# A change to a kernel

A Trainium2 kernel in raw Bass. Each change is traced through the code before it is run; then its result is given, and at the end why.

## The inputs

From the reference program:

~~~python
D_MODEL = 1024
BATCH = 1
SEQ = 256
DEPTH = 1
D_MIX = D_MODEL
ATTN_WIDTH = D_MIX // 2
N_DIFF_HEADS = 4
DIFF_HEAD_DIM = ATTN_WIDTH // (2 * N_DIFF_HEADS)
DIFF_V_DIM = 2 * DIFF_HEAD_DIM
ATTN_QK = N_DIFF_HEADS * 2 * DIFF_HEAD_DIM
POOL_WIDTH = D_MIX - ATTN_WIDTH
POOL_WINDOWS = (2, 4, 8, 16)
N_POOL_GROUPS = len(POOL_WINDOWS)
POOL_GROUP_DIM = POOL_WIDTH // N_POOL_GROUPS
D_IN_PROJ = 2 * ATTN_QK + ATTN_WIDTH + POOL_WIDTH
ROPE_THETA = 500000.0
ROPE_DIM = DIFF_HEAD_DIM // 4
Q_BLOCK = 128
N_EXPERTS = 32
TOP_K = 4
D_EXPERT = D_MODEL
SWIGLU_LIMIT = 7.0
SWIGLU_ALPHA = 1.702
MOE_BLOCK = 128
PLE_DIM = 256
EPS = 1e-6
N_Q_HEADS = 8
N_KV_HEADS = 2
GROUP = N_Q_HEADS // N_KV_HEADS
HEAD_DIM = 64
ROT_DIM = HEAD_DIM // 4
WINDOW = 128
ATTN_BLOCK = 128
ATTN_WIDTH_2 = N_Q_HEADS * HEAD_DIM
KV_WIDTH = N_KV_HEADS * HEAD_DIM
HGRN_HEADS = 4
HGRN_KEY_DIM = 128
HGRN_VAL_DIM = 128
HGRN_KEY_WIDTH = HGRN_HEADS * HGRN_KEY_DIM
HGRN_WIDTH = HGRN_HEADS * HGRN_VAL_DIM
def setup_inputs(seed=0):
    out = dict(first_inputs(seed))
    for name, value in second_inputs(seed + 1).items():
        if name != "x":
            out[name + "_2"] = value
    return out
def setup_inputs(seed=0):
    import zlib
    import numpy as np
    out = dict(_drawn_inputs(seed))
    spreads = {}
    factors = {'lam_k2': 5.372,
     'b_gate': 3.732,
     'b_up': 8.0,
     'b_down': 6.212,
     'ple_gate_norm': 6.747,
     'ple_post_norm': 5.24,
     'norm1_w_2': 4.134,
     'q_norm_w_2': 8.0,
     'k_norm_w_2': 7.299,
     'attn_sinks_2': 200.0,
     'hgrn_lower_bounds_2': 2.836,
     'hgrn_norm_w_2': 20.326,
     'b_router_group_2': 64.0,
     'b_router_expert_2': 64.0,
     'norm2_w_2': 8.0,
     'w_router_group_2': 3.638,
     'w_router_expert_2': 3.527,
     'w_gate_experts_2': 3.305,
     'w_up_experts_2': 3.115,
     'w_down_experts_2': 3.111}
    for name, (base, spread) in spreads.items():
        noise = np.random.default_rng([zlib.crc32(name.encode()), seed]).standard_normal(out[name].shape)
        drawn = base * np.exp(spread * noise) if base else spread * noise
        out[name] = __import__('jax').numpy.asarray(drawn.astype(out[name].dtype))
    for name, factor in factors.items():
        out[name] = (out[name] * factor).astype(out[name].dtype)
    return out
~~~

## The kernel

This version passes the check below. Parts that the changes do not touch are left out, as marked.

~~~python
import math
from contextlib import ExitStack
import numpy as np
import concourse.bass as bass
from concourse import mybir
from concourse.bass import ds
F32 = mybir.dt.float32
I32 = mybir.dt.int32
BF16 = mybir.dt.bfloat16
ALU = mybir.AluOpType
ACT = mybir.ActivationFunctionType
X = mybir.AxisListType.X
P = 128
T = 256
TT = T // P
D = 1024
# ... lines 17 to 19 left out
E = 32
# ... lines 21 to 24 left out
SLOTS = 6
SLOT = 4096
ROPE_THETA = 500000.0
ROT = 16
LEVELS = 7
LAMBDA_INIT = 0.8 - 0.6 * math.exp(-0.3 * 0)
# ... lines 31 to 37 stand in the diff
    sems = {}
    def sem(name):
        if name not in sems:
            sems[name] = ctx.enter_context(nc.semaphore(name))
        return sems[name]
    def sb(name, shape, dt=F32):
        return ctx.enter_context(nc.sbuf_tensor(name, shape, dt))
    with ctx:
        ring = sb("ring", [P, SLOTS, SLOT])
        h = sb("h", [P, TT, D])
        both_x = sb("both_x", [P, 2 * TT * D])
        xs = both_x[:, 0:TT * D].rearrange("p (a n) -> p a n", a=TT)
        xT = both_x[:, TT * D:2 * TT * D].rearrange("p (c t) -> p c t", t=T)
        Z = sb("Z", [P, TT, 4864])
        scr = sb("scr", [P, 9216])
        ps = ctx.enter_context(nc.psum_tensor("ps", [P, 8, 512], F32))
        ident = sb("ident", [P, P])
        zeros = sb("zeros", [P, P])
        ones = sb("ones", [P, P])
        mask_own = sb("mask_own", [P, 2 * P])
        mask_win = sb("mask_win", [P, 2 * P])
        tri = sb("tri", [P, P])
        pair = sb("pair", [P, LEVELS - 1, P // 2])
        iota = sb("iota", [P, CAP])
        sel = sb("sel", [P, E + 1])
        pcol = sb("pcol", [P, 1])
        thr = sb("thr", [P, sum(ROUNDS) - 2])
        gcol = sb("gcol", [P, 5, DC])
        gchunk = sb("gchunk", [P, 4, DC])
        sel2 = sb("sel2", [P, 36])
        freq = sb("freq", [P, ROT // 2])
        posi = sb("posi", [P, 2 * TT], I32)
        posf = sb("posf", [P, 2 * TT])
        ang = sb("ang", [P, 4, 8])
        red = sb("red", [P, 2, 4, 8])
        trig = sb("trig", [P, 2, 4, 8])
        qkw = sb("qkw", [P, 2, 64])
        qkw2 = sb("qkw2", [P, 2, 64])
        lams = sb("lams", [P, 4, 64])
        subln = sb("subln", [P, P])
        brt = sb("brt", [P, E])
        brt2 = sb("brt2", [P, 36])
        sinks = sb("sinks", [P, 8])
# ... lines 81 to 86 stand in the diff
            return ps[:, k, :]
        ss, ms, rt, rstd = (st[:, 2 * k:2 * k + 2] for k in range(4))
        qss, qms, qrt, qrs = (st[:, 8 + 32 * k:40 + 32 * k] for k in range(4))
        lam = st[:, 136:144]
        qkT = scr[:, 0:2048].rearrange("p (g t) -> p g t", t=T)
        sq = scr[:, 0:2048].rearrange("p (a n) -> p a n", a=TT)
# ... lines 93 to 105 left out
        moe = Z[:, 1, :]
        wrt = moe[:, 0:256].rearrange("p (c e) -> p c e", c=DC)
        wrt2 = Z[:, 0, 4096:4608].rearrange("p (c e) -> p c e", c=DC)
        act_g2, act_t2, act_h2 = (Z[:, 0, 4096 + P * k:4096 + P * (k + 1)] for k in range(3))
        xT_flat = xT[:, :, :].rearrange("p c t -> p (c t)")
        parts = (xT_flat[:, 1536:1792], Z[:, 0, 4608:4864])
        STRIPS = (4, 2)
        hT = xs[:, :, :].rearrange("p a n -> p (a n)").rearrange("p (c t) -> p c t", t=T)
# ... lines 114 to 117 left out
        logit = moe[:, 288:360].rearrange("p (a e) -> p a e", a=TT)
        msk, gat, eqs, pre = (moe[:, 360 + 64 * k:424 + 64 * k].rearrange("p (a e) -> p a e", a=TT) for k in range(4))
        rank = moe[:, 616:1128].rearrange("p (a r) -> p a r", a=TT)
        top = moe[:, 1128:1144].rearrange("p (a k) -> p a k", a=TT)
        few = moe[:, 1144:1256]
        one_hot = moe[:, 1256:1384].rearrange("p (a s) -> p a s", a=TT)
        gated = moe[:, 1384:1640].rearrange("p (a n) -> p a n", a=TT)
        back = moe[:, 1640:1896]
        picked = moe[:, 1896:2408]
        hid = moe[:, 2408:2920]
# ... lines 128 to 137 stand in the diff
        X_DVE = {name: n + 1 for n, name in enumerate(("one_hot", "picked", "min", "clip", "prod", "hidden", "gated"))}
        X_ACT = {name: n + 1 for n, name in enumerate(("rows", "sigmoid", "hid", "y"))}
        def cols(name, lo, n):
            src = w[name][0].rearrange("(p c) n -> p c n", p=P)
            return src[:, :, lo:lo + n], src.shape[1], n
# ... lines 143 to 146 left out
        homes = [ring[:, s, :] for s in range(SLOTS)] + [scr[:, 0:SLOT], scr[:, SLOT:2 * SLOT], Z[:, 0, 0:SLOT], both_x[:, :]]
        def slot(s, c, n):
            return homes[s][:, 0:c * n].rearrange("p (c n) -> p c n", c=c)
# ... lines 150 to 153 left out
                  (chunks(W2, 0, 512), 6), (chunks(W2, 512, 256), 8), (chunks(W2, 768, 512), 10),
                  (chunks(W2, 1280, 512), 12), (chunks(W2, 1792, 512), 14), (chunks(W2, 2304, 512), 16),
                  (chunks(W2, 2816, 512), 18), (chunks(W2, 3328, 512), 20), (chunks(W2, 3840, 512), 22),
                  (chunks(W2, 4352, 512), 24), ((w["w_branch_attn_2"][0].rearrange("(k i d) n -> k d i n", k=2, i=4), 4, 1024), 28),
                  (cols("w_branch_hgrn_2", 0, 1024), 32), (cols("w_out_2", 0, 512), 34), (cols("w_out_2", 512, 512), 36)]
# ... lines 159 to 166 stand in the diff
        UPS = ("w_up", "w_up_experts_2")
# ... lines 168 to 187 stand in the diff
                pieces = []
                for name in (GATES[0], UPS[0]):
                    v = src(name, "a (p c) n -> p (a c n)")
                    pieces += [v[:, 0:SLOT], v[:, SLOT:2 * SLOT]]
                v = src(DOWNS[0], "a (j p c) n -> p j (a c n)", j=2)
                pieces += [v[:, 0, :], v[:, 1, :]]
# ... lines 194 to 200 stand in the diff
        AHEAD = ("one_hot", "picked", "rows", "gathered", "turned")
        STEPS = {"act": ["rows", "sigmoid", "back", "hid", "y"], "pe": ["gathered", "turned", "back", "hid", "scattered"]}
        def count(k, q, who, step, p):
            if q[0] == "m":
                before = 0 if k == 0 else E + 1 if step in AHEAD else E
# ... lines 206 to 213 left out
        def stage(eng, k, q, n, name):
            used = sem(f"used{k + 1}" if q[0] == "m" else f"over_used{k}")
            eng.wait_ge(used, n * PER[k] + (LAST[k][name] + 1))
        def middle_full(i):
            s = i % SLOTS
            return full[s], 16 * (1 + IN_FIRST + i // SLOTS + 1)
        p_tok = xT_flat[:, 0:512].rearrange("p (a n) -> p a n", a=TT)
        pT = xT_flat[:, 512:1024].rearrange("p (c t) -> p c t", t=T)
        w_p = xs[:, :, :]
# ... lines 223 to 231 left out
        q_e, k_e = xs[:, 0, :], xs[:, 1, :]
# ... lines 233 to 239 left out
        totals, at = [fg], 0
        for level in range(LEVELS - 1):
            n = T * 4 >> (level + 1)
            totals.append(hq[:, at:at + n])
            at += n
        full = [sem(f"slot_full{s}") for s in range(SLOTS + 4)]
        block = ctx.enter_context(nc.Block())
        @block.sync
        def _(sp):
# ... lines 249 to 251 left out
            for s, (src, c, n) in enumerate(front):
                per = c // FRONT_PIECES[s]
                for part in range(FRONT_PIECES[s]):
                    r = slice(part * per, (part + 1) * per)
                    sp.dma_start(slot(s, c, n)[:, r, :], src[:, r, :]).then_inc(sem("first_half") if s == part == 0 else full[s], 16)
# ... lines 257 to 263 left out
            for k, name in enumerate(("ffn_norm", "norm2_w_2", "ple_gate_norm", "norm1_w_2")):
                late(gchunk[:, k, :], w[name][0].rearrange("(c p) -> p c", p=P))
            for k, name in enumerate(("q_norm_w_2", "k_norm_w_2")):
# ... lines 267 to 275 left out
            def fill_first():
                for i, home, src in expert_loads(0, E - 1, 0):
                    if home < 4:
                        sp.wait_ge(sem("proj"), 2 * home + 2)
                    else:
                        sp.wait_ge(sem("mix_ready"), 4)
                    sp.dma_start(homes[home], src).then_inc(full[home], 16)
                for i, home, src in expert_loads(0, E - 2, 1):
                    if i < 2:
                        sp.wait_ge(sem("out1"), 2 * home - 6)
                    else:
# ... lines 287 to 302 stand in the diff
                        if home < SLOTS:
                            sp.wait_ge(sem("dense2"), last_use[home])
                        else:
# ... lines 306 to 312 stand in the diff
                            sp.wait_ge(sem("used2"), freed_by(i))
                        if at == E - 1 and i > 0:
                            half = SLOT // 2
                            sp.dma_start(homes[home][:, 0:half], src[:, 0:half]).then_inc(sem(f"last_half{i}"), 16)
                            sp.dma_start(homes[home][:, half:SLOT], src[:, half:SLOT]).then_inc(full[home], 16)
                        else:
                            sp.dma_start(homes[home], src).then_inc(full[home], 16)
                for e in range(3, 7):
                    fill_expert(e, e, lambda i: 3 * e + i - (9 if 3 * e + i < 19 else 8))
                with sp.Fori(1, (E - 5) // TRIPLE) as n:
                    for u in range(TRIPLE):
                        fill_expert(n * TRIPLE + (4 + u), 7 + u, lambda i: n * 9 + (3 * (4 + u) + i - 8))
                fill_expert(E - 1, E - 1, lambda i: 3 * (E - 1) + i - 8)
            def fill_leftover(k):
                sp.wait_ge(sem("list"), k + 1)
                n = sp.value_load(lst[0:1, 0:1], min_val=0, max_val=NLIST)
                with sp.If(n > 0):
                    with sp.Fori(0, n) as i:
                        e = sp.value_load(lst[0:1, ds(i + 1, 1)], min_val=0, max_val=E - 1)
                        sp.wait_ge(sem(f"over_used{k}"), i * PER[k])
                        sp.wait_ge(sem(f"used{k + 1}"), PER[k] * E)
                        for i_piece, home, src in expert_loads(k, e, 0):
                            sp.dma_start(homes[home], src).then_inc(sem(f"over_full{k}_{i_piece}"), 16)
                    sp.wait_ge(sem(f"over_used{k}"), n * PER[k])
# ... lines 337 to 343 stand in the diff
                    sp.wait_ge(sem("used1"), last_in_first[s] + 1)
                else:
                    sp.wait_ge(sem("dense2"), middle[i - SLOTS][1])
                if i == ATTN_PIECE:
                    sp.dma_start(slot(s, c, n)[0:64], src[0]).then_inc(sem("attn_half"), 16)
                    sp.dma_start(slot(s, c, n)[64:P], src[1]).then_inc(full[s], 16)
                    continue
                sp.dma_start(slot(s, c, n), src).then_inc(full[s], 16)
            last_use = [max(x[1] for x in middle[s::SLOTS]) for s in range(SLOTS)]
# ... lines 353 to 360 left out
        def _(pool):
# ... lines 362 to 391 left out
            for g, win in enumerate((2, 4, 8, 16)):
# ... lines 393 to 412 left out
            for part in range(3):
                for i, name in enumerate(("b_gate", "b_up")):
# ... lines 415 to 445 left out
        def _(act):
            def load(dst, src, name="small_loaded"):
                act.dma_start(dst, src, allow_slow_non_contiguous=src.shape[-1] * src.ap[-1][0] != src.shape[-1]).then_inc(sem(name), 16)
            def norm(k, ready):
                for a in range(TT):
                    ready(a)
                    dump = {A_NORM: xs[:, a, :], F_NORM: f_squares[a], N2_NORM: n2_squares[a]}.get(k, squares_out[:, a, :])
# ... lines 453 to 457 left out
            for k, name in enumerate(("positions", "positions_2")):
# ... lines 459 to 463 left out
            for k, name in enumerate(("q_norm", "k_norm")):
                small(qkw[:, k, :], w[name][0].partition_broadcast(P))
            for k, name in enumerate(("lam_q1", "lam_k1", "lam_q2", "lam_k2")):
# ... lines 467 to 521 left out
            def experts(k, ready):
# ... lines 523 to 537 left out
                def sigmoid(q, p, n):
# ... lines 539 to 541 left out
                    else:
                        stage(act, k, q, n, "gate_up")
# ... lines 544 to 551 left out
                def leave_y(q, p, n):
                    stage(act, k, q, n, "down")
                    act.copy(y[:, 0:(512, 256)[k]], bank((7, 5)[k])[:, 0:(512, 256)[k]]).then_inc(done_by(q, "act", "y"), 1)
                def leave_rows(q, p):
                    after(act, k, q, "pe", "gathered", p)
                    act.copy(rows[k], bank(6)[:, 0:(512, 256)[k]]).then_inc(done_by(q, "act", "rows"), 1)
                q = f"m{k}_"
                leave_rows(q, 0)
                if k == 0:
                    def chained(p):
                        sigmoid(q, p, p)
                        leave_back(q, p)
                        leave_rows(q, p + 1)
                        leave_hid(q, p)
                        leave_y(q, p, p)
                    with act.Fori(0, EMB_AT) as p:
                        chained(p)
                    act.wait_ge(sem("p_turned"), 1)
                    act.copy(pT, bank(5).rearrange("p (c t) -> p c t", c=2)).then_inc(sem("p_copied"), 1)
                    for a in range(TT):
                        act.wait_ge(sem("emb_copied"), a + 1)
                        act.activation((Z[:, 0, 3072:4096], xs[:, 1, :])[a], emb[a], ACT.Square,
                                       accum_out=qss[:, a:a + 1]).then_inc(sem("emb_sumsq"), 1)
                    act.wait_ge(sem("mean_sq"), EMB_NTH)
                    act.activation(qrt[:, 0:2], qms[:, 0:2], ACT.Sqrt).then_inc(sem("root"), 1)
                    with act.Fori(EMB_AT, EXTRA_AT) as p:
                        chained(p)
                    p = EXTRA_AT
                    act.wait_ge(sem("x_pe"), X_PE["gathered"])
                    act.copy(rows[0][:, 0:256], bank(6)[:, 0:256]).then_inc(sem("x_act"), 1)
# ... lines 582 to 584 left out
                    act.activation(x_t, x_g, ACT.Sigmoid, scale=1.702).then_inc(sem("x_act"), 1)
                    leave_hid(q, p)
                    act.wait_ge(sem("x_pe"), X_PE["hid"])
                    act.copy(x_hid, bank(6)[:, 0:256]).then_inc(sem("x_act"), 1)
                    act.wait_ge(sem("x_pe"), X_PE["down"])
                    act.copy(y[:, 0:512], bank(7)).then_inc(done_by(q, "act", "y"), 1)
                    leave_rows(q, p + 1)
                    act.wait_ge(sem("used1"), 6 * p + 6)
                    act.copy(x_back, bank(5)[:, 256:512])
                    for t in range(4):
                        r, c = 64 * (t // 2), 256 * (t % 2)
                        last = act.copy(x_y[r:r + 32, c:c + 256], bank(5)[32 * t:32 * (t + 1), 0:256])
                    last.then_inc(sem("x_act"), 1)
                    with act.Fori(EXTRA_AT + 1, E) as p:
                        chained(p)
                else:
                    with act.Fori(0, E - 1) as p:
# ... lines 602 to 613 left out
                with act.If(n > 0):
                    with act.Fori(0, n) as p:
# ... lines 616 to 629 left out
            def leave_gate(b):
                a, n = b // 2, b % 2
                act.wait_ge(sem("dense2"), b + 1)
                act.activation(xs[:, a, 512 * n:512 * (n + 1)], bank(b), ACT.Sigmoid, scale=rstd[:, a:a + 1]).then_inc(sem("ple_gate"), 1)
# ... lines 634 to 660 left out
            act.activation(xs[:, 0, :], hq, ACT.Sigmoid).then_inc(sem("q_sig"), 1)
# ... lines 662 to 668 left out
            for a, sc in enumerate((sA0, sA1)):
# ... lines 670 to 690 left out
        def _(dve):
# ... lines 692 to 697 left out
            def norm(k):
# ... lines 699 to 702 left out
                for a in range(TT):
                    ts(xs[:, a, :], h[:, a, :], rstd[:, a:a + 1], None, ALU.mult).then_inc(sem("norm_xs"), 1)
# ... lines 705 to 716 left out
            def rope(view, which, ngroup):
# ... lines 718 to 723 left out
                for k, (x, y) in enumerate(((t1, cos), (t2, sin), (t2, cos), (t1, sin))):
# ... lines 725 to 745 left out
            for f, shift in enumerate((0.0, 0.25)):
# ... lines 747 to 802 left out
            for a in range(TT):
                dve.wait_ge(sem("pool_y"), a + 1)
                tt(xs[:, a, 512:1024], bank(4 + a), pscale, ALU.mult).then_inc(sem("mix_ready"), 1)
# ... lines 806 to 820 left out
            for a in range(TT):
                tt(xs[:, a, 0:512].rearrange("p (g d) -> p g d", d=P), o[:, 4 * a:4 * a + 4, :],
# ... lines 823 to 839 left out
            def experts(k):
# ... lines 841 to 953 left out
                fits, start, before, first, below = (few[0:E, c:c + 1] for c in (18, 24 if k == 0 else 18, 25, 26, 27))
# ... lines 955 to 969 left out
                if k == 0:
                    step(dve.tensor_copy(few[0:E, 24:26], bank(7)[0:E, 400:402]))
                    dve.wait_ge(sem("listing_dve"), 1)
                    step(stt(out=first, in0=before, scalar=0.0, in1=fits, op0=ALU.is_equal, op1=ALU.mult))
                    step(ts(below, before, 1.0, None, ALU.min))
                    step(tt(start, start, below, ALU.subtract))
                    step(tt(extra, extra, first, ALU.subtract))
# ... lines 977 to 987 left out
                if k == 0:
                    chosen, found = row[:, 33:34], row[:, 34:35]
                    own, gap, place, rank_of = (row[:, c:c + 1] for c in (35, 36, 37, 38))
                    by_place, moved = order_row[:, 0, 0:E + 1], order_row[:, 1, 0:E + 1]
                    step(ts(own, found, -float(E - 1 - EXTRA_AT), float(E - 1 - EXTRA_AT), ALU.mult, ALU.add))
                    step(tt(own, own, chosen, ALU.add))
                    ts(rank_of, own, float(E - NO_RANK), found, ALU.add, ALU.mult)
                    step(ts(gap, own, -1.0, float(E - 1 - EXTRA_AT), ALU.mult, ALU.add))
                    step(ts(place, own, -float(E - 1), None, ALU.add))
                    step(ts(by_place, iota[0:1, 0:E + 1], float(E - 1), -1.0, ALU.min, ALU.mult))
                    step(ts(moved, by_place, place, gap, ALU.is_equal, ALU.mult))
                    step(stt(out=moved, in0=moved, scalar=float(E - 1), in1=by_place, op0=ALU.add, op1=ALU.add))
                    step(dve.tensor_copy(moved[:, EXTRA_AT:EXTRA_AT + 1], own))
# ... lines 1001 to 1009 left out
                if k == 0:
                    dve.wait_ge(sem("list"), 1)
                    def at(p):
                        return dve.value_load(lst[0:1, ds(p + ORDER, 1)], min_val=0, max_val=E - 1)
                    def chained(p):
                        own_e, next_e = at(p), at(p + 1)
                        gate(q, p, own_e, own_e)
                        choose(q, next_e)
                        activate(q, p, p)
                        choose_bias(q, next_e)
                        leave(q, p)
                        gather(q, p + 1)
                    def chained_with_extra(p):
                        def x_done(ins):
                            ins.then_inc(sem("x_dve"), 1)
                        own_e, next_e = at(p), at(p + 1)
# ... lines 1026 to 1033 left out
                        x_done(tt(x_picked.rearrange("p (c j s) -> p c j s", **by_chunk),
# ... lines 1035 to 1039 left out
                        dve.wait_ge(sem("used1"), 6 * p + 4)
                        x_done(ts(x_g, bank(6)[:, 0:256], 7.0, None, ALU.min))
                        x_done(ts(x_h, bank(6)[:, 256:512], 7.0, -7.0, ALU.min, ALU.max))
                        leave(q, p)
                        dve.wait_ge(sem("x_dve"), X_DVE["clip"])
                        x_done(stt(out=x_h, in0=x_h, scalar=1.0, in1=x_g, op0=ALU.add, op1=ALU.mult))
                        dve.wait_ge(sem("x_dve"), X_DVE["prod"])
                        dve.wait_ge(sem("x_act"), X_ACT["sigmoid"])
                        x_done(tt(x_h, x_h, x_t, ALU.mult))
# ... lines 1049 to 1057 left out
                    with dve.Fori(0, EMB_AT) as p:
                        chained(p)
# ... lines 1060 to 1062 left out
                    dve.wait_ge(sem("emb_sumsq"), 2)
# ... lines 1064 to 1069 left out
                    with dve.Fori(EMB_AT, EXTRA_AT) as p:
                        chained(p)
                    chained_with_extra(EXTRA_AT)
                    with dve.Fori(EXTRA_AT + 1, E) as p:
                        chained(p)
                    after(dve, k, q, "dve", "picked", E)
                else:
                    def chained(p, ahead=True):
                        gate(q, p, p, p)
                        if ahead:
                            choose(q, p + 1)
                        activate(q, p, p)
                        if ahead:
                            gather(q, p + 1)
                    with dve.Fori(0, E - 1) as p:
                        chained(p)
                    chained(E - 1, False)
# ... lines 1087 to 1089 left out
                with dve.If(n > 0):
                    with dve.Fori(0, n) as p:
# ... lines 1092 to 1129 left out
            def embed(b):
                dve.wait_ge(sem("ple_gate"), b + 1)
                e = emb[b // 2][:, 512 * (b % 2):512 * (b % 2 + 1)]
                step(tt(e, e, half(xs, b), ALU.mult))
# ... lines 1134 to 1183 left out
            step(tt(hq, hq, xs[:, 0, :], ALU.mult))
# ... lines 1185 to 1199 left out
            for a, sc in enumerate((sA0, sA1)):
# ... lines 1201 to 1210 left out
            def level(k):
# ... lines 1212 to 1214 left out
                whole = totals[k].rearrange("p (b two) -> p b two", two=2)
                n = whole.shape[1]
                if k < LEVELS - 1:
                    dve.tensor_tensor(totals[k + 1], whole[:, :, 0], whole[:, :, 1], ALU.mult).then_inc(sem("total"), 1)
                for v, other in ((q_e, 0), (k_e, 1)):
                    v = split(v, size)[:, :, 1 - other, :]
                    tt(v, v, whole[:, :, other, None].broadcast_to([P, n, size]), ALU.mult).then_inc(sem("level"), 1)
# ... lines 1222 to 1250 left out
            for a, sc in enumerate((sA0, sA1)):
# ... lines 1252 to 1277 left out
            for b in range(4):
# ... lines 1279 to 1281 left out
                tt(xs[:, a, r], bank(b), Z[:, a, 1792 + 512 * n:2304 + 512 * n], ALU.mult).then_inc(sem("branch_a"), 1)
# ... lines 1283 to 1286 left out
            for b in range(4):
# ... lines 1288 to 1292 left out
                tt(xs[:, a, r], xs[:, a, r], t, ALU.add).then_inc(sem("mixed"), 1)
# ... lines 1294 to 1299 left out
        def _(pe):
# ... lines 1301 to 1308 left out
            def project_in(j):
                u, a = j // 2, j % 2
                pe.wait_ge(sem("norm_xT"), 2 * a + 2)
                pe.wait_ge(*((full[u], 16) if j else (sem("first_half"), 16)))
                if j >= 2:
                    pe.wait_ge(sem("z_copied"), j - 1)
                for c in range(DC):
                    if j == 0 and c == DC // 2:
                        pe.wait_ge(full[0], 16)
                    last = pe.matmul(bank(j % 2), xT[:, c, a * P:(a + 1) * P], slot(u, DC, 512)[:, c, :],
# ... lines 1319 to 1374 left out
            def out_half(b, half):
                n, a = b // 2, b % 2
                pe.wait_ge(full[4 + n], 16)
                for c in range(4 * half, 4 * half + 4):
                    last = pe.matmul(bank((4, 5, 0, 1)[b]), xT[:, c, a * P:(a + 1) * P], slot(4 + n, DC, 512)[:, c, :],
# ... lines 1380 to 1383 left out
            for a in range(TT):
                turn_chunks(bank(2 + a), xs[:, a, 512:1024])
# ... lines 1386 to 1402 left out
            for a in range(TT):
                turn_chunks(bank(6 + a), xs[:, a, 0:512])
# ... lines 1405 to 1418 left out
            def experts(k):
# ... lines 1420 to 1465 left out
                def turn_rows(q, p):
                    after(pe, k, q, "act", "rows", p)
                    n = (4, 2)[k]
                    for c in range(n):
                        last = pe.transpose(bank(6)[:, c * P:(c + 1) * P], rows[k][:, c:n * P:n], ident[:, :])
# ... lines 1471 to 1483 left out
                def gate_up_slot(s, where, filled):
                    filled(s)
                    v = slot(where(s), 4, 1024)
# ... lines 1487 to 1490 left out
                def gate_up(q, p, where, filled, freed, second_half=None, between=None):
                    if k == 0:
                        gate_up_bias(q, p)
                        for s in range(4):
                            if s == 2 and between:
                                between()
                            gate_up_slot(s, where, filled).then_inc(freed, 1)
                        return
                    after(pe, k, q, "dve", "picked", p)
                    for s in range(2):
                        if s == 1 and between:
                            between()
                        filled(s)
                        v = slot(where(s), DC, 512)
                        for c in range(DC):
                            if c == DC // 2 and second_half:
                                second_half(s)
                            chunk = 4 * (c % 2) + c // 2
                            for t in range(4):
                                last = pe.matmul(bank(4)[CAP2 * t:CAP2 * (t + 1), P * s:P * (s + 1)],
                                                 picked[:, chunk * CAP2:(chunk + 1) * CAP2], v[:, c, t:512:4],
                                                 start=c == 0, stop=True, skip_group_check=True)
                        last.then_inc(freed, 1)
# ... lines 1514 to 1526 left out
                def down(q, p, where, filled, freed, second_half=None):
                    after(pe, k, q, "act", "hid", p)
                    if k == 1:
                        filled(2)
                        v = slot(where(2), 4, 1024)
                        for j in range(4):
                            if j == 2 and second_half:
                                second_half(2)
                            for t in range(4):
                                last = pe.matmul(bank(5)[CAP2 * t:CAP2 * (t + 1), 0:T], hid[:, CAP2 * j:CAP2 * (j + 1)],
                                                 v[:, j, T * t:T * (t + 1)], start=j == 0, stop=True, skip_group_check=True)
                        last.then_inc(freed, 1)
                        return
                    after(pe, k, q, "dve", "hid", p)
                    for g in range(2):
                        down_slot(g, where, filled).then_inc(freed, 1)
                def down_slot(g, where, filled):
                    filled(4 + g)
                    v = slot(where(4 + g), 4, 1024)
# ... lines 1546 to 1560 left out
                            r = slice(CAP2 * t, CAP2 * (t + 1))
                            last = pe.matmul(bank(t)[:, 256 * a:256 * (a + 1)], back[r, a * P:(a + 1) * P],
                                             y[r, 0:T], start=False, stop=True, skip_group_check=True)
                    last.then_inc(done_by(q, "pe", "scattered"), 1)
                def rest(q, p, where, filled, freed):
                    after(pe, k, q, "act", "back", p)
# ... lines 1567 to 1586 stand in the diff
                pe.wait_ge(sem("listing_dve"), 2 * k + 1)
                if k == 0:
                    pe.wait_ge(sem("gates_copied"), 1)
                width = (2, 1)[k]
                pe.matmul(bank(7)[0:E, 400:400 + width], tri[0:E, 0:E], few[0:E, 17:17 + width], start=True, stop=True)\
                    .then_inc(sem("listing_pe"), 1)
# ... lines 1593 to 1595 left out
                def list_rounds():
                    pe.wait_ge(sem("listing_dve"), 2 * k + 2)
                    row = bank(7)[0:1, 410:445]
                    if k == 0:
                        first = few[0:E, 26:27]
                        pe.matmul(row[:, 33:34], first, pcol[0:E, :], start=True, stop=True)
                        pe.matmul(row[:, 34:35], first, ones[0:E, 0:1], start=True, stop=True)
                    pe.matmul(row[:, 0:1], ones[0:E, 0:1], few[0:E, 17:18], start=True, stop=True)
                    pe.matmul(row[:, 1:17], pcol[0:E, :], few[0:E, 32:48], start=True, stop=True)
# ... lines 1605 to 1612 stand in the diff
                        gather_rows(q, p + 1)
# ... lines 1614 to 1622 stand in the diff
                            for t in range(4):
                                last = pe.matmul(bank(6)[32 * t:32 * (t + 1), out:out + 256], x_picked[:, 32 * chunk:32 * (chunk + 1)],
                                                 v[:, c, t:1024:4], start=False, stop=True, skip_group_check=True)
                        return last
                    def x_bias(i):
                        for t in range(4):
# ... lines 1629 to 1635 stand in the diff
                                last = pe.matmul(bank(6)[32 * j:32 * (j + 1), 0:256].rearrange("p (q c) -> p q c", c=2),
                                                 one_hot[:, a, 0:32], h[:, a, :].rearrange("p (q c) -> p q c", c=DC)[:, :, 2 * j:2 * (j + 1)],
                                                 start=a == 0, stop=a == TT - 1, skip_group_check=True)
                        last.then_inc(sem("x_pe"), 1)
                        gate_up_bias(q, p)
                        gate_up_slot(0, where, filled)
                        pe.wait_ge(sem("x_act"), X_ACT["rows"])
                        for c in range(2):
                            last = pe.transpose(bank(6)[:, c * P:(c + 1) * P], rows[0][:, c:256:2], ident[:, :])
                        last.then_inc(sem("x_pe"), 1)
                        gate_up_slot(1, where, filled).then_inc(sem("x_pe"), 1)
                        pe.wait_ge(sem("x_dve"), X_DVE["picked"])
                        x_bias(0)
                        x_gate_up(0).then_inc(freed, 1)
                        x_gate_up(1).then_inc(freed, 1)
                        gate_up_slot(2, where, filled)
                        x_bias(1)
                        x_gate_up(2).then_inc(freed, 1)
                        gate_up_slot(3, where, filled).then_inc(sem("x_pe"), 1)
                        x_gate_up(3).then_inc(freed, 1)
# ... lines 1656 to 1661 left out
                        down_slot(0, where, filled)
                        pe.wait_ge(sem("x_dve"), X_DVE["hidden"])
                        for j in range(2):
                            last = pe.transpose(bank(6)[:, j * P:(j + 1) * P], x_h[:, j * P:(j + 1) * P], ident[:, :])
                        last.then_inc(sem("x_pe"), 1)
                        down_slot(1, where, filled).then_inc(sem("x_pe"), 1)
# ... lines 1668 to 1673 left out
                        for g in range(2):
                            v = slot(where(4 + g), 4, 1024)
                            for c in range(4):
                                for t in range(4):
                                    last = pe.matmul(bank(5)[32 * t:32 * (t + 1), 0:256], x_hid[:, g * P + 32 * c:g * P + 32 * (c + 1)],
                                                     v[:, c, 256 * t:256 * (t + 1)], start=g == 0 and c == 0, stop=True, skip_group_check=True)
                            last.then_inc(freed, 1)
                            if g == 0:
# ... lines 1682 to 1688 stand in the diff
                                          start=False, stop=True, skip_group_check=True)
                        back_turn(q, p + 1)
                        gather_rows(q, p + 2)
# ... lines 1692 to 1711 stand in the diff
                            last = pe.transpose(bank(5)[:, c * T + a * P:c * T + (a + 1) * P], p_tok[:, a, c:256:2], ident[:, :])
                    last.then_inc(sem("p_turned"), 1)
                    pe.wait_ge(sem("p_copied"), 1)
                    for a in range(TT):
                        if a == 1:
                            pe.wait_ge(sem("emb_copied"), 1)
                        for n in range(2):
                            for c in range(2):
                                last = pe.matmul(bank(4 + n), pT[:, c, a * P:(a + 1) * P], w_p[:, c, 512 * n:512 * (n + 1)],
# ... lines 1721 to 1737 stand in the diff
                        gather_rows(q, p + 1)
# ... lines 1739 to 1751 stand in the diff
                        else:
                            pe.wait_ge(sem(f"last_half{i}"), 16)
                    def second_half(i):
                        if i > 0:
                            whole(i)
                    scatter(q, E - 2)
                    back_turn(q, E - 1)
                    gate_up(q, E - 1, where, first_half, freed, second_half)
                    after(pe, k, q, "act", "back", E - 1)
                    hid_turn(q, E - 1)
                    down(q, E - 1, where, first_half, freed, second_half)
# ... lines 1763 to 1766 left out
                with pe.If(n > 0):
                    with pe.Fori(0, n) as p:
                        def filled(s):
                            pe.wait_ge(sem(f"over_full{k}_{s}"), 16 * (p + 1))
                        freed = sem(f"over_used{k}")
                        def where(i):
                            return place(k, 0, i)
                        gather_rows(q, p)
                        turn_rows(q, p)
                        gate_up(q, p, where, filled, freed)
                        back_turn(q, p)
                        rest(q, p, where, filled, freed)
# ... lines 1779 to 1791 left out
            def ple_gate(b):
# ... lines 1793 to 1795 left out
                v = slot(n, DC, 512)
# ... lines 1797 to 1812 left out
            def project(i, between=None):
# ... lines 1814 to 1820 left out
                v = slot(m % SLOTS, DC, n)
# ... lines 1822 to 1826 left out
                else:
                    for c in range(DC):
                        if c == DC // 2 and between:
                            between()
# ... lines 1831 to 1880 left out
            def products(k):
# ... lines 1882 to 1884 left out
                rows = P if k < LEVELS - 1 else size
                for n in range(4):
                    for a in range(TT):
                        g = n * TT + a
                        last = pe.matmul(bank(2 + k % 2)[0:rows, g * 64:(g + 1) * 64].rearrange("p (b j) -> p b j", j=size),
                                         tokens(k_e, n, a)[:, 0:rows], split(tokens(q_e, n, a), size)[:, :, 1, :],
# ... lines 1891 to 1953 left out
            v_a, v_h = slot(12 % SLOTS, 4, 1024), slot(13 % SLOTS, 4, 1024)
# ... lines 1955 to 1969 left out
            for b in range(4):
                pe.wait_ge(sem("mixed"), 2 * (b // 2) + 2)
                turn(bank(b), xs[:, b // 2, :], 4 * (b % 2), DC, 4, "mix_turned")
            pe.wait_ge(sem("mix_copied_act"), 5)
            pe.wait_ge(sem("mix_copied_dve"), 3)
            for b in range(4):
                n, a = b // 2, b % 2
                pe.wait_ge(*middle_full(14 + n))
                v = slot(2 + n, DC, 512)
# ... lines 1979 to 2003 left out
~~~

## The check

Each version is built for the chip and then run in the instruction-level simulator with its race detector on. The run must end, and the outputs must be finite and agree with the reference within bounds. A version can fail by a data race, a semaphore race, a deadlock, NaN or inf, wrong values, a read of memory that it has not written, or a refusal by the build. The simulator fills memory that was never written with NaN and refuses most reads of bytes that still belong to an earlier tile.

## Change 1, to the kernel above

~~~diff
--- before.py
+++ after.py
@@ -31,7 +31,7 @@
 A_NORM, F_NORM, G_NORM, N1_NORM, N2_NORM = range(5)
 NORM_NTH = (1, 5, 7, 8, 11)
 QK_NTH, SUB_NTH, EMB_NTH, QK2_NTH, HG_NTH = (2, 3), 4, 6, 9, 10
-BIAS_AT, EMB_AT, EXTRA_AT = 9, 13, 18
+EMB_AT, NINE_AT, EXTRA_AT = 5, 8, 18
 Q, K, U, V = range(4)
 def two_blocks(nc, w, out):
     ctx = ExitStack()
@@ -81,6 +81,7 @@
         lbc = sb("lbc", [P, 2, 4])
         lb = sb("lb", [P, 3, 4])
         hnorm = sb("hnorm", [P, P])
+        rows0 = sb("rows0", [P, 512])
         st = sb("st", [P, 160])
         lst = sb("lst", [1, 80], I32)
         def bank(k):
@@ -128,10 +129,10 @@
         y = moe[:, 2920:3432]
         pick_bias = moe[:, 3432:3432 + CAP // 2].bitcast(BF16)
         gates_T = moe[0:E, 3496:3496 + T]
-        rows = (xT_flat[:, 1024:1536], moe[:, 3432:3688])
-        spare = xs[:, :, :].rearrange("p a n -> p (a n)")
-        x_picked, x_hid, x_g, x_t, x_h, x_back = (spare[:, 256 * k:256 * (k + 1)] for k in range(6))
-        x_y = spare[:, 1536:2048]
+        rows = (rows0[:, :], moe[:, 3432:3688])
+        spare = Z[:, 0, 2048:3072]
+        x_picked, x_hid, x_g, x_t = (spare[:, 256 * k:256 * (k + 1)] for k in range(4))
+        x_h, x_back, x_y = Z[:, 0, 4608:4864], moe[:, 3496:3752], spare[:, 512:1024]
         order_row = xT_flat[0:1, 1792:2016].rearrange("p (k n) -> p k n", n=56)
         ORDER, RANK_OF_EXTRA, NO_RANK = 34, 68, ROUNDS[0] * E
         X_PE = {name: n + 1 for n, name in enumerate(("gathered", "turned", "gate", "up", "hid", "down", "back"))}
@@ -159,8 +160,9 @@
         ATTN_PIECE = 12
         in_slot = [len(range(s, len(middle), SLOTS)) for s in range(SLOTS)]
         FRONT_PIECES = [2] + [1] * (SLOTS - 1)
-        IN_FIRST = E * 6 // 8
-        FULL0 = ([1] * SLOTS + [0] * 2, [1 + IN_FIRST + n for n in in_slot] + [IN_FIRST] * 2 + [0] * 2)
+        IN_FIRST = NINE_AT * 6 // 8 + (E - NINE_AT) * 6 // 9
+        FULL0 = ([1] * SLOTS + [0] * 4,
+                 [1 + IN_FIRST + n for n in in_slot] + [IN_FIRST] * 2 + [0, (E - NINE_AT) * 6 // 9])
         FF = (1024, 512)
         HC = (4, 2)
         GATES = ("w_gate", "w_gate_experts_2")
@@ -168,20 +170,24 @@
         DOWNS = ("w_down", "w_down_experts_2")
         PER = (6, 3)
         HOME = ((0, 1, 2, 3, 6, 7, 4, 5), (4, 5, 0, 1, 6, 7, 8, 2, 3))
-        QUAD, TRIPLE = 4, 3
-        ROUND = (QUAD, TRIPLE)
+        TRIPLE = 3
         TOPK = (4, 2)
         NR = (32, 36)
-        def place(k, u, i):
-            return HOME[k][(PER[k] * u + i) % len(HOME[k])]
-        def earlier_uses(k, u, i):
-            return (PER[k] * u + i) // len(HOME[k])
         ONCE = 9
+        def first_place(n):
+            if n < 6 * NINE_AT:
+                return HOME[0][n % 8], n // 8
+            m = n - 6 * NINE_AT
+            if m % 9 == 0:
+                return ONCE, m // 9
+            return HOME[0][m % 9 - 1], 6 * NINE_AT // 8 + m // 9
         def second_place(n):
             if n <= ONCE:
                 return (HOME[1][n] if n < ONCE else ONCE), 0
             return HOME[1][(n - 1) % 9], (n - 1) // 9
-        def expert_loads(k, e, u, place=place):
+        def place(k, p, i):
+            return (first_place, second_place)[k](PER[k] * p + i)[0]
+        def expert_loads(k, e, p):
             def src(name, text, **sizes):
                 return w[name][0, ds(e, 1)].rearrange(text, p=P, **sizes)
             if k == 0:
@@ -194,7 +200,7 @@
             else:
                 pieces = [src(GATES[1], "a (p c) n -> p (a c n)"), src(UPS[1], "a (p c) n -> p (a c n)"),
                           src(DOWNS[1], "a (p j) n -> p (a j n)")]
-            return [(i, place(k, u, i), piece) for i, piece in enumerate(pieces)]
+            return [(i, place(k, p, i), piece) for i, piece in enumerate(pieces)]
         LAST = ({"gate": 1, "up": 3, "down": 5}, {"gate_up": 1, "down": 2})
         NEXT = (["one_hot", "one_hot", "bias", "picked"], ["one_hot", "one_hot", "picked"])
         OWN = (["gated", "gated", "gate_min", "clip", "prod", "hidden", "hid"], ["gated", "gated", "prod", "hidden"])
@@ -287,16 +293,19 @@
                         sp.wait_ge(sem("used1"), i - 1)
                     sp.dma_start(homes[home], src).then_inc(full[home], 16)
                 sp.wait_ge(sem("list"), 1)
-                def fill_listed(p, u):
+                def fill_listed(p, at):
                     e = sp.value_load(lst[0:1, ds(p + ORDER, 1)], min_val=0, max_val=E - 1)
-                    for i, home, src in expert_loads(0, e, u):
-                        sp.wait_ge(sem("used1"), p * 6 + (i - 7))
+                    for i, home, src in expert_loads(0, e, at):
+                        if p is at and 6 * at + i == 6 * NINE_AT:
+                            sp.wait_ge(sem("emb_sumsq"), 2)
+                        else:
+                            sp.wait_ge(sem("used1"), p * 6 + (i - (7 if at < NINE_AT else 8)))
                         sp.dma_start(homes[home], src).then_inc(full[home], 16)
-                for p in (2, 3):
+                for p in range(2, NINE_AT + TRIPLE):
                     fill_listed(p, p)
-                with sp.Fori(1, E // QUAD) as n:
-                    for u in range(QUAD):
-                        fill_listed(n * QUAD + u, u)
+                with sp.Fori(1, (E - NINE_AT) // TRIPLE) as n:
+                    for at in range(NINE_AT, NINE_AT + TRIPLE):
+                        fill_listed(n * TRIPLE + at, at)
             def fill_second():
                 for u in range(TRIPLE):
                     for i, home, src in expert_loads(1, u, u):
@@ -306,7 +315,7 @@
                             sp.wait_ge(sem("mixed"), 4)
                         sp.dma_start(homes[home], src).then_inc(full[home], 16)
                 def fill_expert(e, at, freed_by):
-                    for i, home, src in expert_loads(1, e, at, lambda k, at, i: second_place(3 * at + i)[0]):
+                    for i, home, src in expert_loads(1, e, at):
                         if home == ONCE:
                             sp.wait_ge(sem("partial"), 2)
                         else:
@@ -337,7 +346,7 @@
                     sp.sem_inc(sem("over_left"), 1)
             fill_first()
             fill_leftover(0)
-            last_in_first = {HOME[0][i % 8]: i for i in range(6 * E - 8, 6 * E)}
+            last_in_first = {first_place(i)[0]: i for i in range(6 * E - 9, 6 * E)}
             for i, ((src, c, n), _) in enumerate(middle):
                 s = i % SLOTS
                 if i < SLOTS:
@@ -1567,20 +1576,11 @@
                     hid_turn(q, p)
                     down(q, p, where, filled, freed)
                     scatter(q, p)
-                def main(n, u):
-                    def where(i):
-                        return place(0, u, i)
+                def weights(p, n=0):
                     def filled(i):
-                        home, per_round = where(i), PER[0] * QUAD // len(HOME[0])
-                        pe.wait_ge(full[home], n * (16 * per_round) + 16 * (earlier_uses(0, u, i) + 1 + FULL0[0][home]))
-                    return where, filled, sem("used1")
-                def main2(e, n=0):
-                    def where(i):
-                        return second_place(3 * e + i)[0]
-                    def filled(i):
-                        home, earlier = second_place(3 * e + i)
-                        pe.wait_ge(full[home], n * 16 + 16 * (earlier + 1 + FULL0[1][home]))
-                    return where, filled, sem("used2")
+                        home, earlier = (first_place, second_place)[k](PER[k] * p + i)
+                        pe.wait_ge(full[home], n * (16 * PER[k] * TRIPLE // 9) + 16 * (earlier + 1 + FULL0[k][home]))
+                    return lambda i: place(k, p, i), filled, sem(f"used{k + 1}")
                 q = f"m{k}_"
                 fill((2, 1)[k])
                 gather_rows(q, 0)
@@ -1605,8 +1605,8 @@
                     pe.matmul(row[:, 17:33], few[0:E, (24, 18)[k]:(25, 19)[k]], few[0:E, 32:48], start=True, stop=True)\
                         .then_inc(sem("listing_pe"), 1)
                 if k == 0:
-                    def chained(p, n, u, prev):
-                        gate_up(q, p, *main(n, u), between=None if prev is not None else list_rounds)
+                    def chained(p, prev, *pieces):
+                        gate_up(q, p, *pieces, between=None if prev is not None else list_rounds)
                         if prev is not None:
                             scatter(q, prev)
                         back_turn(q, p)
@@ -1614,9 +1614,9 @@
                         after(pe, k, q, "act", "back", p)
                         hid_turn(q, p)
                         turn_rows(q, p + 1)
-                        down(q, p, *main(n, u))
+                        down(q, p, *pieces)
                     def x_gate_up(s):
-                        v, out = slot(place(0, EXTRA_AT % QUAD, s), 4, 1024), 256 * (s // 2)
+                        v, out = slot(place(0, EXTRA_AT, s), 4, 1024), 256 * (s // 2)
                         for c in range(4):
                             cc = 4 * (s % 2) + c
                             chunk = 4 * (cc % 2) + cc // 2
@@ -1629,7 +1629,7 @@
                             pe.matmul(bank(6)[32 * t:32 * (t + 1), 256 * i:256 * (i + 1)], pick_bias[:, 0:32],
                                       bias_gu[:, D * i + t:D * (i + 1):4], start=True, stop=True, skip_group_check=True)
                     def chained_with_extra(p):
-                        where, filled, freed = main(p // QUAD, p % QUAD)
+                        where, filled, freed = weights(p)
                         pe.wait_ge(sem("x_dve"), X_DVE["one_hot"])
                         for a in range(TT):
                             for j in range(4):
@@ -1682,7 +1682,7 @@
                                 turn_rows(q, p + 1)
                         scatter(q, p)
                         pe.wait_ge(sem("x_act"), X_ACT["y"])
-                        gate_up(q, p + 1, *main((p + 1) // QUAD, (p + 1) % QUAD))
+                        gate_up(q, p + 1, *weights(p + 1))
                         for a in range(TT):
                             for j in range(2):
                                 pe.matmul(bank(2 * a + j), x_back[64 * j:64 * j + 32, a * P:(a + 1) * P], x_y[64 * j:64 * j + 32, :],
@@ -1692,20 +1692,13 @@
                         after(pe, k, q, "act", "back", p + 1)
                         hid_turn(q, p + 1)
                         turn_rows(q, p + 2)
-                        down(q, p + 1, *main((p + 1) // QUAD, (p + 1) % QUAD))
-                    def four(n):
-                        for u in range(1, QUAD):
-                            chained(n * QUAD + u, n, u, n * QUAD + (u - 1))
-                        chained(n * QUAD + QUAD, n + 1, 0, n * QUAD + (QUAD - 1))
-                    chained(0, 0, 0, None)
-                    with pe.Fori(0, (BIAS_AT - 1) // QUAD) as n:
-                        four(n)
+                        down(q, p + 1, *weights(p + 1))
+                    for p in range(EMB_AT):
+                        chained(p, p - 1 if p else None, *weights(p))
                     for a in range(TT):
                         for j in range(2):
                             pe.matmul(bank(2 * a + j), gates_T[:, a * P:(a + 1) * P], bias_dn[:, 512 * j:512 * (j + 1)],
                                       start=False, stop=True, skip_group_check=True)
-                    with pe.Fori((BIAS_AT - 1) // QUAD, (EMB_AT - 1) // QUAD) as n:
-                        four(n)
                     pe.wait_ge(sem("p_loaded"), 32)
                     for c in range(2):
                         for a in range(TT):
@@ -1721,17 +1714,20 @@
                                                  start=c == 0, stop=c == 1)
                         last.then_inc(sem("emb_dense"), 1)
                     pe.wait_ge(sem("emb_copied"), 2)
-                    with pe.Fori((EMB_AT - 1) // QUAD, (EXTRA_AT - 2) // QUAD) as n:
-                        four(n)
-                    chained(EXTRA_AT - 1, (EXTRA_AT - 1) // QUAD, (EXTRA_AT - 1) % QUAD, EXTRA_AT - 2)
+                    def rounds(first, last):
+                        with pe.Fori(0, (last - first) // TRIPLE) as n:
+                            for p in range(first, first + TRIPLE):
+                                chained(n * TRIPLE + p, n * TRIPLE + (p - 1), *weights(p, n))
+                    for p in range(EMB_AT, NINE_AT):
+                        chained(p, p - 1, *weights(p))
+                    rounds(NINE_AT, EXTRA_AT - 1)
+                    chained(EXTRA_AT - 1, EXTRA_AT - 2, *weights(EXTRA_AT - 1))
                     chained_with_extra(EXTRA_AT)
-                    with pe.Fori((EXTRA_AT + 2) // QUAD, E // QUAD) as n:
-                        for u in range(QUAD):
-                            chained(n * QUAD + u, n, u, n * QUAD + (u - 1))
+                    rounds(EXTRA_AT + 2, E)
                     scatter(q, E - 1)
                 else:
-                    def chained(p, prev, *weights):
-                        gate_up(q, p, *weights, between=None if prev is not None else list_rounds)
+                    def chained(p, prev, *pieces):
+                        gate_up(q, p, *pieces, between=None if prev is not None else list_rounds)
                         if prev is not None:
                             scatter(q, prev)
                         back_turn(q, p)
@@ -1739,13 +1735,13 @@
                         after(pe, k, q, "act", "back", p)
                         hid_turn(q, p)
                         turn_rows(q, p + 1)
-                        down(q, p, *weights)
+                        down(q, p, *pieces)
                     for p in range(4):
-                        chained(p, p - 1 if p else None, *main2(p))
+                        chained(p, p - 1 if p else None, *weights(p))
                     with pe.Fori(0, (E - 5) // TRIPLE) as n:
                         for u in range(4, 4 + TRIPLE):
-                            chained(n * TRIPLE + u, n * TRIPLE + (u - 1), *main2(u, n))
-                    where, whole, freed = main2(E - 1)
+                            chained(n * TRIPLE + u, n * TRIPLE + (u - 1), *weights(u, n))
+                    where, whole, freed = weights(E - 1)
                     def first_half(i):
                         if i == 0:
                             whole(0)
~~~

### Trace

1. The diff, in order.
 - Constants: `BIAS_AT` goes, `EMB_AT` 13→5, new `NINE_AT` = 8.
 - New tensor `rows0` [128, 512]. `rows[0]` moves there from `xT_flat[:, 1024:1536]`.
 - The extra expert's buffers leave `xs` for `Z[:, 0, 2048:3072]`, `Z[:, 0, 4608:4864]` and `moe[:, 3496:3752]`.
 - `IN_FIRST` and `FULL0` are recomputed.
 - `first_place` adds home 9 (`both_x`) to the first expert stage. `place` and `expert_loads` take the position p.
 - `fill_listed`, its loops, `fill_expert` and `last_in_first` change.
 - PE: one `weights` replaces `main` and `main2`. The loops are recut, and the bias and embedding blocks come after p = 4.

2. Space. `rows0` costs 2048 bytes per partition. The large tensors `ring` 98304, `h` 8192, `both_x` 16384, `Z` 38912 and `scr` 36864 make 198656. `ident`, `zeros`, `ones`, `tri`, the two masks and `pair` add 1536+512+2048+1536, giving 204288. `iota` with CAP 64 (from `one_hot`, 128 columns over two tiles) gives 204544. `sel`, `pcol`, `gcol`, `gchunk`, `sel2`, `freq`, `posi`, `posf` add 632: 205176. `ang`, `red`, `trig` add 640: 205816. `qkw`, `qkw2`, `lams`, `subln` add 2560: 208376. `brt`, `brt2`, `sinks`, `lbc`, `lb` add 384: 208760. `hnorm`, `rows0`, `st`, `lst` add 3520: 212280. `thr` depends on `ROUNDS`, a left-out line; its ten entries cost 40 bytes, giving 212320. The Trainium skill's SBUF page leaves 224 − 16, about 208 KiB, or about 212,800 bytes. About 500 bytes remain, and rounding the few small tensors to 32 bytes costs under 200. It fits, narrowly.

3. Does a load overwrite a home before PE frees it? For p < 8 piece n = 6p+i uses `HOME[0][n % 8]`. Its predecessor n−8 is free at used1 ≥ n−7, and the wait is `p * 6 + (i - 7)`. At p = 8, i = 1: n = 49, m = 1, home 0. Its predecessor is piece 40, so 41 is needed, and 48+1−8 = 41. Piece 56 (m = 8, home 5) follows 47, needs 48, and waits for 48. Piece 57 (m = 9, home 9) follows 48, needs 49, and waits for 49. From there the distance is 9 and the formula n−8 is exact.

4. Do the load loops cover every position? `range(2, 11)` gives 2 to 10. `Fori(1, 8)` gives 3n + 8..10, that is 11 to 31. Eighteen pieces per round is twice nine, so static homes from `at` are right. The last `lst` index is 31+34 = 65, below 80. `p is at` holds only for the unrolled calls, which pass one object twice. In the loop it is False and the used1 wait applies.

5. PE wait counts. Piece 48: `(9, 0)`, so full[9] ≥ 16, its first load. Piece 49: earlier 6; home 0 has taken one front load and pieces 0, 8, .., 40, so 16·(6+1+1) is the eighth completion. In `rounds`, n adds 16·18/9 = 32, two loads per home. `rounds(8, 17)` runs three trips, 8 to 16; then 17, then 18 and 19 in the extra block. `rounds(20, 32)` runs four trips, 20 to 31. At p = 31, n = 3: the static base is p = 22, m = 84..89, plus two loads per trip, which equals direct evaluation at m = 138..143. `full` has `SLOTS + 4` = 10 entries, so index 9 exists.

6. Second stage. `IN_FIRST` = 48/8 + 144/9 = 6+16 = 22 per home 0..7, as loaded. Home 9 gets 16 loads, and `FULL0[1][9]` = 16, so second-stage piece 9 waits for 16·17. Home 8 has 0. `middle_full` takes `IN_FIRST`. `last_in_first` covers pieces 183..191, nine distinct homes, each ring slot's last use included. The multiplier for k = 1 is 16·9/9 = 16, as before.

7. Is `both_x` free when piece 48 lands? Its tenants are `w_p`, `p_tok`, `pT`, the second squares dump `xs[:, 1, :]`, and `order_row`. The load waits for `emb_sumsq` ≥ 2. ScalarE raises it after `emb_copied`, which follows PE's reads of `pT` and `w_p`; the second increment is on the activation that writes `xs[:, 1, :]`. `order_row` is written on VectorE, and the `emb_copied` increments come from VectorE later. `rows[0]` and all six extra buffers have left `both_x`. The later norm writes `both_x` after PE has scattered the last expert, hence after it read home 9.

8. Can that wait deadlock? Before it, sync has issued pieces 0..47, that is positions 0..7. The embedding block needs positions 0..4 only. Its input load, counted by `p_loaded`, stands in left-out lines; no printed line ties it to a used1 value above 30. PE, ScalarE and VectorE all break at the same `EMB_AT` = 5. PE runs `chained(0..4)`, then bias and embedding, then 5, 6, 7.

9. Is the bias matmul too early? It was after p = 8 with no wait of its own, so its operands were ordered by something earlier: `gates_copied` is waited on before `list_rounds`, within p = 0. The order of `bias_dn`'s load is in left-out lines. The matmuls use start=False on banks 0 to 3 between two scatters, as scatter itself does. `gates_T` is final by `gates_copied`.

10. Overlaps among the moved buffers. `x_y` = Z 2560:3072 covers `x_g` and `x_t`. ScalarE writes `x_y` after used1 ≥ 6p+6, whose last increment PE gives after waiting for `X_DVE["hidden"]` and the `x_hid` copy. VectorE's last reads of `x_g` ("prod") and `x_t` ("hidden") are therefore done. `x_hid` (2304:2560) and `x_picked` (2048:2304) are apart. `x_back` overlays `gates_T`, last seen read by PE after p = 4, well ordered before p = 18. It misses `pick_bias` at 3432:3464. `rows[1]` belongs to the second stage.

11. Who else owns Z columns 2048:3072 and 4608:4864 at p = 18? `parts[1]` is the printed owner of the latter; its uses, like the homes of `emb`, `bias_dn`, `bias_gu` and the first stage's activations, are in left-out lines. The printed lines show Z 3072:4096 as the squares dump and home 8 in the second stage. No conflict is visible.

12. Who writes the new names first? `leave_rows` fills all 512 columns of `rows0` before `turn_rows` reads them with step 4; the extra writes 0:256 and transposes exactly those. PE reads `x_y` and `x_back` on partitions 0..31 and 64..95, and `x_y` is written there. All new homes are fp32 SBUF, legal for PE, ScalarE and VectorE.

13. Extra block with nine homes: p = 18 holds all six of its pieces before the first is freed, while nine homes exist and loads 108..113 need used1 no higher than 105. PE has reached 108 by then. `x_gate_up` uses `place(0, 18, s)`, the same home that `filled` awaited.

14. Weighing. Every printed count closes. The riskiest new access is the DMA of piece 48 into `both_x`, closed by `sp.wait_ge(sem("emb_sumsq"), 2)`. What remains is the narrow space and the unseen tenants of Z 2048:3072. The forecast is a pass.

Verdict before the run: it passes the check (chance of passing: 80 in 100).

### Result

The version passed the check. It also gave the right result on a Trainium2 chip.

## Why change 1 passed

A near version failed with a data race:

~~~text
RaceCondition: Single-core race (core 0)
WRITE(both_x) without proper synchronization with prior op READ(both_x) which is PE instruction #841, but this WRITE is only synchronized with PE instructions through #835. The current op is SDMA packets on HWDGE queue of SP (qSPDynamicHW) engines 0,1,2,3,4,5,6,7,8,9,10,11,12,13,14,15 (#82 on engine 0).
Prior Instruction I-3970 :  PE Matmult out=[dt.float32@ps_set+264192:[[4096, 64], [1, 512]]] in=[dt.float32@both_x_set+512:[[4096, 128], [1, 512]], dt.float32@Z_set+6760:[[9728, 128], [1, 64]]] start_tensor_calc=False stop_tensor_calc=True tile_size=(128, 64) tile_position=(0, 64) 
[cut]
~~~

From that version to this one:

~~~diff
--- before.py
+++ after.py
@@ -297,5 +297,5 @@
                     e = sp.value_load(lst[0:1, ds(p + ORDER, 1)], min_val=0, max_val=E - 1)
                     for i, home, src in expert_loads(0, e, at):
-                        if p is at and home == ONCE:
+                        if p is at and 6 * at + i == 6 * NINE_AT:
                             sp.wait_ge(sem("emb_sumsq"), 2)
                         else:
~~~

The most fragile place is the reuse of `both_x`, home `ONCE`. `first_place` sends pieces 48, 57, 66 and so on there. Each has a different earlier reader. Before piece 48 it is the embedding work, closed by `sp.wait_ge(sem("emb_sumsq"), 2)`. Before piece 57 it is PE's read of piece 48, closed by `sp.wait_ge(sem("used1"), p * 6 + (i - (7 if at < NINE_AT else 8)))`, which for p = 9, i = 3 gives 54 + 3 − 8 = 49. That is the count PE reaches once it has finished piece 48.

The near version tested `home == ONCE`. Among the unrolled positions 8, 9 and 10 that is true for pieces 48 and 57, so piece 57 waited only for `emb_sumsq` at 2, already reached, and had no wait on `used1` ≥ 49. The message shows it: a write of `both_x` from the SP queue against a PE matmul reading `both_x_set+512`. Its other operand is `Z_set+6760`, which is 4864 + 1896, the start of `picked`. So the reader is a weight matmul; that it reads piece 48 and the write is piece 57 is likely, since the message names no piece. Together with `p is at`, the test `6 * at + i == 6 * NINE_AT` is true for piece 48 alone. The deciding rule comes from the code: each load must wait for the last reader of its home's previous contents.

The trace in hindsight. The forecast was right. Step 3 decided it: piece 57 follows 48 and waits for 49, the ordering the near version lacked. Step 4 adds that the loads inside the loop always wait on `used1`, and step 7 that piece 48 waits for `emb_sumsq`.

Step 13 is false where it says "p = 18 holds all six of its pieces before the first is freed". `x_gate_up(0).then_inc(freed, 1)` comes when only pieces 0 and 1 have been awaited; pieces 2 to 5 are awaited later. Its bounds 105 and 108 are right, so nothing changes. Step 7 gives an incomplete list of the tenants of `both_x`: the printed views `parts[0]` (`xT_flat[:, 1536:1792]`) and `hT` (over `xs`) lie there too. It also counts six extra buffers that left `both_x`, where the diff moves seven, `x_y` included. The runs found no fault in either place.

Steps 7, 8, 9 and 11 rested partly on left-out lines. The build settles the space sum of step 2, and the simulator and chip runs found no fault in the Z columns that step 11 left open.

To carry over. When a buffer joins a rotation of load targets, check that the wait for its earlier tenant stands alone for the first load only, and that every later load waits for the reader of the load before it, in the unrolled trips too.
